# A change to a kernel

A Trainium2 kernel in raw Bass. Each change is traced through the code before it is run; then its result is given, and at the end why.

## The inputs

From the reference program:

~~~python
D_MODEL = 1024
BATCH = 1
SEQ = 256
DEPTH = 1
GRID_W = 64
CTX_LEN = 256
HEAD_DIM = 64
A_HEADS = 4
R_HEADS = 4
R_DK = 64
R_DV = 128
A_QK = A_HEADS * 2 * HEAD_DIM
A_V = A_HEADS * 2 * HEAD_DIM
R_QK = R_HEADS * R_DK
R_V = R_HEADS * R_DV
D_IN = 2 * A_QK + A_V + 2 * R_QK + 2 * R_V
D_MIX = A_V + R_V
Q_BLOCK = 128
RET_CHUNK = 128
ROPE_BASE = 10000.0
N_EXPERTS = 64
N_GROUPS = 8
TOPK_GROUPS = 4
TOP_K = 8
D_EXPERT = D_MODEL // 4
D_SHARED = D_MODEL // 4
ROUTED_SCALE = 2.5
MOE_BLOCK = 128
NORM_EPS = 1e-6
DEPTH_2 = 2
CHUNK = 64
N_EVEN = (DEPTH_2 + 1) // 2
N_ODD = DEPTH_2 // 2
DEEPNORM_ALPHA = (2.0 * DEPTH_2) ** 0.25
DEEPNORM_BETA = (8.0 * DEPTH_2) ** -0.25
D_FF = 2816
N_SUB = 3
LN_EPS = 1e-5
RMS_EPS = 1e-6
NEG_INF = -1e30
A_HEADS_2 = 8
A_HEAD_DIM = 64
A_WIDTH = A_HEADS_2 * A_HEAD_DIM
IDX_HEADS = 8
IDX_DIM = 64
TOPK_MAX = 256
SPARSE_Q_BLOCK = 32
B_HEADS = 4
B_HEAD_DIM = 128
B_WIDTH = B_HEADS * B_HEAD_DIM
CONV_K = 4
EVEN_IN = sum(EVEN_SIZES)
C_HEADS = 16
def setup_inputs(seed=0):
    out = dict(first_inputs(seed))
    for name, value in second_inputs(seed + 1).items():
        if name != "x":
            out[name + "_2"] = value
    return out
def setup_inputs(seed=0):
    import zlib
    import numpy as np
    out = dict(_drawn_inputs(seed))
    spreads = {}
    factors = {'lambda_k1': 8.0,
     'lambda_q2': 8.0,
     'mod_b_2': 3.779,
     'gdn_a_log_2': 8.0,
     'gdn_dt_bias_2': 2.959,
     'gdn_norm_g_2': 8.0,
     'mla_q_norm_g_2': 8.0,
     'mla_kv_norm_g_2': 8.0}
    for name, (base, spread) in spreads.items():
        noise = np.random.default_rng([zlib.crc32(name.encode()), seed]).standard_normal(out[name].shape)
        drawn = base * np.exp(spread * noise) if base else spread * noise
        out[name] = __import__('jax').numpy.asarray(drawn.astype(out[name].dtype))
    for name, factor in factors.items():
        out[name] = (out[name] * factor).astype(out[name].dtype)
    return out
~~~

## The kernel

This version passes the check below. Parts that the changes do not touch are left out, as marked.

~~~python
import math
from contextlib import ExitStack
import numpy as np
import concourse.bass as bass
from concourse import mybir
P = 128
D = 1024
KT = D // P
T = 256
TT = T // P
HALF = 256
N_EXP = 64
# ... lines 13 to 15 left out
SLOT = KT * HALF
# ... lines 17 to 30 left out
FFN_UNITS = D_FF // HALF
# ... lines 32 to 68 left out
def shape_constants():
# ... lines 70 to 88 left out
    for kt in range(2):
# ... lines 90 to 92 left out
    for kt in range(2):
# ... lines 94 to 117 left out
    before = np.concatenate([(kt * P + p)[:, None] < tok[None, :] for kt in range(2)], axis=1).astype(np.float32)
# ... lines 119 to 124 left out
    return {"k_before": before, "k_moe": moe, "k_heads": heads, "k_always": always, "k_dist": dist, "k_dirs": dirs, "k_chunk": chunk, "k_rot": rot}
def build(nc, A, out, h2_rows, moe_rows):
# ... lines 127 to 132 left out
    with ctx:
        sems = {}
        def S(name):
            if name not in sems:
                sems[name] = ctx.enter_context(nc.semaphore(name))
            return sems[name]
        def sb(name, shape, dt=F32):
            return ctx.enter_context(nc.sbuf_tensor(name, shape, dt))
        BIG = sb("ring", [P, 17, SLOT])
# ... lines 142 to 144 left out
        XS = sb("x_streams", [P, 2, KT, T])
        H = sb("h", [P, 2, KT, T])
        SQ = sb("squares", [P, KT, T])
        HID = sb("hidden", [P, 2, 2, T])
        SIL = sb("silu_gate", [P, 2, 2, T])
        GW = sb("expert_weight", [P, 2, T])
# ... lines 151 to 157 left out
        CS = sb("silu_c", [P, 3, KT])
        RW = sb("router_w", [P, KT, N_EXP])
        BC = sb("broadcast_params", [P, 512])
        SM = sb("small", [P, 256])
        AACC = sb("ada_acc", [P, 4, HALF])
        MC = sb("moe_const", [P, 260])
# ... lines 164 to 166 left out
        PS = ctx.enter_context(nc.psum_tensor("ps", [P, 8, 512], F32))
        IDN, ONES = K0[:, 0:128], K0[:, 128:256]
        COS, SIN, SWP = K0[:, 256:512], K0[:, 512:768], K0[:, 768:896]
        AXS = XS[:, 0]
        X = XS[:, 1]
# ... lines 172 to 184 left out
        def small(at, n=1):
# ... lines 186 to 190 left out
        def take(name, bank, full=None, free=None):
# ... lines 192 to 209 left out
        def plan(name, bank, full=None, free=None):
            return settle(take(name, bank, full, free))
        loads = []
        released = []
        def load(view, width, rel):
# ... lines 215 to 223 stand in the diff
            plan(f"pj{j}", j % 3, free=("raw_ready", j + 1))
            plan(f"sw{j}", 3 + j % 2)
        for n in range(2):
# ... lines 227 to 229 left out
        for n in range(12):
# ... lines 231 to 236 left out
            load(A["w_in"][n], SLOT, rel)
        L_ADA, L_PROJ = 0, 8
# ... lines 239 to 255 left out
        def plan_out(tag, w):
            out_loads[tag] = len(loads)
            for n in range(4):
                last_free = {"wout": ("x_ready", 1), "hout": ("residual", 2), "mout": ("residual", 5)}[tag]
                u = plan(f"{tag}{n}", 4 + n, free=last_free if n == 3 else None)
                load(w[n], SLOT, u.full)
        plan_out("wout", A["w_out"])
        plan("ms_second", 0)
        plan("router", 1, free=("router_sigmoid", 1))
# ... lines 265 to 292 left out
        CELL = {part: n for n, part in enumerate(NEED)}
# ... lines 294 to 306 left out
        def plan_units(tag, n, gate, up, down):
# ... lines 308 to 323 left out
            for kind, e in order:
                if kind == "g":
                    load(gate[e], SLOT, uses[f"{tag}_gate{e}"].full)
                elif kind == "u":
                    load(up[e], SLOT, uses[f"{tag}_up{e}"].full)
                else:
                    load(down[e], SLOT, ("units_down", unit0 + e + 1))
            unit0 += n
            ph[tag] = q
        plan("ms_third", 1)
        def plan_ffn(tag, l, s):
            plan_units(tag, FFN_UNITS, A["ffn_gate"][2 * l + s], A["ffn_up"][2 * l + s], A["ffn_down"][2 * l + s])
# ... lines 336 to 354 left out
        hyb_turn = [hyb_slots[:n].count(kind) + 1 for n, kind in enumerate(hyb_slots)]
        L_HYB = len(loads)
        for n, kind in enumerate(hyb_slots):
            turn = hyb_turn[n]
            u = plan(f"hy{n}", n % 4, free=("cin_ready", turn) if kind == "bq" else ("bz_silu", turn) if kind == "bz"
                     else ("hy_copied", 6 + turn if kind == "av" else n + 1))
            load(A["hyb_in"][n], SLOT, u.full)
# ... lines 362 to 404 left out
        plan_out("hout", A["hyb_w_out"])
# ... lines 406 to 411 left out
        for n, w in enumerate([256, 256, 160]):
            u = plan(f"ml{n}", n, free=("latent_copied", n + 1))
            load(A[f"mla_in{n}"], KT * w, u.full)
# ... lines 415 to 421 left out
        for n in range(4):
            load(A["mla_q_up"][n], 3 * 384, uses[f"mq{2 * n + 1}"].full)
# ... lines 424 to 429 left out
        for n in range(2):
            load(A["mla_kv_up"][n], 2 * 1024, uses[f"mv{2 * n + 1}"].full)
        plan_attn("mla", 16)
        plan_out("mout", A["mla_w_out"])
# ... lines 434 to 438 left out
        def slot_view(L, width, kt=KT):
            return WR[:, L % SLOTS, 0:kt * width].rearrange("p (k n) -> p k n", k=kt)
        SQ1 = ar(4096, KT, 512)
# ... lines 442 to 455 left out
        SD = AXS.rearrange("p (s k) t -> p s k t", s=2)
        ATTM = HID[:, :, :, :].rearrange("p a b t -> p (a b) t")
        RETM = U_IN[:, 4:8, :]
        MSQ = ar(13568, KT, T)
        SEL4 = ar(17664, 4, P)
        DIST = SQ[:, :, :].rearrange("p (a k) t -> p a k t", a=2)
        ADROW = [buf[0:2, a].rearrange("p b t -> p (b t)") for buf in (SIL, HID) for a in range(2)]
        ROWS = ar(0, 2, 8, D)
        H2T = SQ[:, :, :].rearrange("p (t a) n -> p t (a n)", t=2)
        halves = lambda x: [x[:, 4 * b:4 * b + 4, :].rearrange("p a n -> p (a n)") for b in range(2)]
        XG = halves(AXS) + halves(U_IN)
        XGT = [MIX[:, 4 * b:4 * b + 4, :].rearrange("p a (c n) -> p a c n", c=2) for b in range(2)]
        YB = [MR[:, 0, 0:D], MR[:, 0, D:2 * D]] + halves(SQ)
# ... lines 469 to 473 left out
        C2_EARLY = SIL[:, :, :, :].rearrange("p a b t -> p (a b t)")
# ... lines 475 to 478 left out
        BEFORE = GW
        C_SLOT, C_ROW0, C_TOK, C_J64, C_J = MC[:, 0:64], MC[:, 64:66], MC[:, 66:68], MC[:, 68:100], MC[:, 100:132]
        C_EROW = MC[0:N_EXP, 132:260]
# ... lines 482 to 510 left out
        RS_, VN, ST = SQ[:, 0:2, :].rearrange("p a t -> p (a t)"), SQ[:, 2:4, :].rearrange("p a t -> p (a t)"), SQ[:, 4:6, :].rearrange("p a t -> p (a t)")
        OT = ar(17136, 4, T)
        OSQ = ar(7680, 4, T)
        L2SQ = SQ[:, :, :]
# ... lines 515 to 568 left out
        ROOT = {n: k + 1 for k, n in enumerate(["first", "heads_a", "heads_r", "second", "third", "l2", "delta", "latent"])}
        block = ctx.enter_context(nc.Block())
        @block.sync
        def _(sp):
            for s in range(2):
                sp.dma_start(XS[:, s].rearrange("p k t -> p (k t)"), A["streams"][s]).then_inc(S("streams_in"), 16)
            sp.dma_start(K0[:, :], A["k_always"][:, :]).then_inc(S("always_in"), 16)
# ... lines 576 to 583 left out
            fetch_all(L_ADA, 20)
            fetch_all(out_loads["wout"], 4)
            def shared(name, dst, slots):
                for slot in slots:
                    wait(sp, released[18 + slot])
                sp.dma_start(dst, A[name]).then_inc(S(f"{name}_in"), 16)
            def base(q, part, *free):
# ... lines 591 to 597 left out
                if part == "down":
                    src = A["exp_down"][2 * q * P:(2 * q + 2) * P, :].rearrange("(e p) n -> p e n", e=2)
                else:
                    expert = 2 * q + (part == "up_b")
                    src = A["exp_up"][expert * P:(expert + 1) * P, :].rearrange("p (a n) -> p a n", a=2)
# ... lines 603 to 644 left out
        def _(pe):
            mm = nc.tensor.matmul
            def weights(L):
                pe.wait_ge(S(f"weights_in{L % SLOTS}"), 16 * (L // SLOTS + 1))
            def open_bank(name):
                u = uses[name]
                if u.prev is not None:
                    wait(pe, u.prev.free)
                return PS[:, u.bank]
# ... lines 654 to 675 stand in the diff
                    pe.wait_ge(S("ada_row_copied"), q // 4 + 1)
                last = nc.tensor.transpose(b[:, 2 * q:2 * q + 2], ADROW[q // 4][:, (q % 4) * P:(q % 4 + 1) * P],
                                           IDN[0:2, 0:2])
            full(last, "ada_col")
            pe.wait_ge(S("h_ready"), 1)
            def swap(j):
                b = open_bank(f"sw{j}")
                pe.wait_ge(S("raw_ready"), j + 1)
# ... lines 684 to 689 stand in the diff
                wide = not (j < 4 or j in (8, 9))
                b = open_bank(f"pj{j}")
                for kt in range(KT):
# ... lines 693 to 698 left out
            for n in range(2):
                L = L_PROJ + 6 + n
                weights(L)
                w = slot_view(L, HALF)
# ... lines 703 to 708 left out
            def token_values(n):
                L = L_PROJ + 8 + n // 2
                weights(L)
                w = slot_view(L, HALF)
                b = open_bank(f"vt{n}")
                for m in range(2):
                    tt = 2 * (n % 2) + m
                    for kt in range(KT):
                        last = mm(b[:, m * HALF:(m + 1) * HALF], H[:, tt // 2, kt, (tt % 2) * P:(tt % 2 + 1) * P], w[:, kt, :],
# ... lines 718 to 734 left out
            def diff_turn(u):
                pe.wait_ge(S("diff_weights"), u + 1)
                b = open_bank(f"dt{u}")
                for kb in range(4):
                    last = nc.tensor.transpose(b[:, kb * P:(kb + 1) * P], PR[:, u % 2, 0, kb * P:(kb + 1) * P], IDN)
# ... lines 740 to 764 left out
            def head_spread(names, sel, row, ready):
                wait(pe, ready)
                for n, name in enumerate(names):
# ... lines 768 to 799 left out
            def project_out(tag, k, norm=None, halves=((0, KT),), between=None, first=None):
                for a, z in halves:
                    wait(pe, ("mix_ready", k) if z == KT else first)
                    for n in range(4):
                        L = out_loads[tag] + n
                        if a == 0:
                            weights(L)
                            open_bank(f"{tag}{n}")
                        w = slot_view(L, HALF)
# ... lines 809 to 825 left out
            def feature_sum(name, src, ready, k):
                pe.wait_ge(S(ready), k)
                b = open_bank(name)
# ... lines 829 to 836 stand in the diff
                for kt in range(KT):
                    last = mm(b[:, tt * N_EXP:(tt + 1) * N_EXP], U_IN[:, kt, tt * P:(tt + 1) * P], RW[:, kt, :],
                              start=kt == 0, stop=kt == KT - 1)
            full(last, "router")
            for n in range(4):
                b = open_bank(f"h2t{n}")
                tt, half = n // 2, n % 2
                for q in range(4):
                    last = nc.tensor.transpose(b[:, q * P:(q + 1) * P], U_IN[:, 4 * half + q, tt * P:(tt + 1) * P], IDN)
                full(last, f"h2t{n}")
            pe.wait_ge(S("shared_up_in"), 16)
            for g, name in enumerate(("sh_gate", "sh_up")):
# ... lines 849 to 856 left out
            mm(b[:, 0:64], BEFORE[:, 0, 0:P], ROUTE_X[:, 0, :], start=True, stop=True)
            mm(b[:, 64:128], BEFORE[:, 0, P:2 * P], ROUTE_X[:, 0, :], start=True, stop=False)
            mm(b[:, 64:128], BEFORE[:, 1, P:2 * P], ROUTE_X[:, 1, :], start=False, stop=True)
# ... lines 860 to 864 left out
            for kt in range(KT):
                b = open_bank(f"sh_y{kt // 2}") if kt % 2 == 0 else b
                for m in range(2):
                    last = mm(b[:, (kt % 2) * T:(kt % 2 + 1) * T], SH_DOWN[:, m, kt * P:(kt + 1) * P], HID[:, 0, m, :],
# ... lines 869 to 883 left out
            for q, src in enumerate((ROUTE_G, ROUTE_D)):
                for tt in range(TT):
                    last = nc.tensor.transpose(b[0:N_EXP, q * T + tt * P:q * T + (tt + 1) * P], src[:, tt, :], IDN)
            full(last, "ov_a")
            b = open_bank("ov_b")
            for tt in range(TT):
                nc.tensor.transpose(b[0:N_EXP, tt * P:(tt + 1) * P], ROUTE_W[:, tt, :], IDN)
            for q, src in enumerate((OV_BEG, OV_END)):
                last = nc.tensor.transpose(b[0:N_EXP, T + q * P:T + (q + 1) * P], src, IDN)
# ... lines 893 to 898 left out
            def gather_in(i):
                bs = [open_bank(f"mx{i}{x}") for x in "ab"]
                pe.wait_ge(S(f"rows_in{i % LOOKAHEAD}"), 16 * (i // LOOKAHEAD + 1))
                for k in range(KT):
                    last = nc.tensor.transpose(bs[k // 4][:, (k % 4) * P:(k % 4 + 1) * P], XG[i % LOOKAHEAD][:, k * P:(k + 1) * P], IDN)
# ... lines 904 to 924 left out
            def hidden_turn(i):
                b = open_bank(f"mh{i}")
                wait(pe, uses[f"mg{i}"].free)
                h = HID[:, i % 2, 0, :].rearrange("p (n m) -> p m n", m=2)
                for m in range(2):
                    last = nc.tensor.transpose(b[:, m * P:(m + 1) * P], h[:, m, :], IDN)
                full(last, f"mh{i}")
            def down(i):
# ... lines 933 to 942 left out
                ht = HID[:, i % 2, 1, :].rearrange("p (m n) -> p m n", m=2)
# ... lines 944 to 967 left out
            for k in range(0, 8, 2):
                wait(pe, back_in(1, k))
                for k in (k, k + 1):
                    for kt in range(KT):
                        mm(y_of(kt)[:, P:2 * P], ROWS[:, 1, k, kt * P:(kt + 1) * P], IDN,
                           start=k == 0 and kt % 2 == 0, stop=k == 7 and kt % 2 == 1)
            pe.wait_ge(S("routed"), ADDED)
            for kt in range(KT):
# ... lines 976 to 982 stand in the diff
                d_at = lambda e: q.L0 + (3 * e + 4 if e < q.n - 1 else 3 * q.n - 1)
                def open_up(e):
# ... lines 985 to 989 left out
                def first_up():
                    parts = open_up(0)
                    for L, u in parts:
                        weights(L)
                    for kt in range(KT):
                        u_ready(phase, kt)
                        for L, u in parts:
                            w = slot_view(L, HALF)
# ... lines 998 to 1002 left out
                def up(e):
                    for L, u in open_up(e):
                        weights(L)
                        w = slot_view(L, HALF)
# ... lines 1007 to 1011 left out
                def down(e, banks, first=False, last_unit=False):
                    w = slot_view(d_at(e), D, 2)
                    for kt in range(2 * banks[0], 2 * banks[-1] + 2):
                        for m in range(2):
                            ins = mm(y_of(kt), w[:, m, kt * P:(kt + 1) * P], HID[:, e % 2, m, :],
                                     start=first and m == 0 and kt % 2 == 0, stop=last_unit and m == 1 and kt % 2 == 1)
                    return ins
                def hidden(e):
                    pe.wait_ge(S("hidden_ready"), q.unit0 + e + 1)
                    weights(d_at(e))
# ... lines 1022 to 1040 left out
            def layer_norm(tag, k, ytag):
                b = open_bank(f"{tag}_sum")
                c = open_bank(f"{tag}_sq")
                for n, bank in enumerate((b, c)):
# ... lines 1045 to 1051 left out
                for kt in (6, 7):
                    pe.wait_ge(S("squared_part"), 4 * k + kt - 7)
                    last = mm(c[:, 0:T], ONES, SQ[:, kt, :], start=False, stop=kt == 7)
                full(last, f"{tag}_sq")
            def u_ready(phase, kt):
                for n, (a, _) in enumerate(GROUPS):
# ... lines 1058 to 1082 left out
            def pair_up(names, L0, phase):
                banks = [open_bank(x) for x in names]
                ws = []
                for n in range(2):
                    weights(L0 + n)
                    ws.append(slot_view(L0 + n, HALF))
                for kt in range(KT):
                    u_ready(phase, kt)
                    for n, b in enumerate(banks):
# ... lines 1092 to 1097 left out
            for n, kind in enumerate(hyb_slots):
# ... lines 1099 to 1102 left out
                L = L_HYB + n
                weights(L)
                w = slot_view(L, HALF)
# ... lines 1106 to 1122 left out
            for tt in range(TT):
                last = nc.tensor.transpose(b[0:4, T + tt * P:T + (tt + 1) * P], s_beta[:, 4 * tt:4 * tt + 4], IDN)
            full(last, "gd_rows")
            for n, name in enumerate(("l2_q", "l2_k")):
# ... lines 1127 to 1129 left out
            for tt in range(TT):
                last = nc.tensor.transpose(b[:, 4 * tt:4 * tt + 4], GRW[:, tt * P:(tt + 1) * P], IDN[0:4, 0:4])
            full(last, "gd_cols")
            pe.wait_ge(S("hy_copied"), 8)
            def attention(tag, heads, score, value, probs, att, beside=None):
# ... lines 1135 to 1155 left out
                for h in range(heads):
                    pe.wait_ge(S("att_weights"), k0 + h + 1)
                    b = open_bank(f"{tag}_t{h}")
                    for kb in range(TT):
                        for qt in range(TT):
                            last = nc.tensor.transpose(b[:, kb * T + qt * P:kb * T + (qt + 1) * P],
                                                       probs[:, h % 2, qt, kb * P:(kb + 1) * P], IDN)
# ... lines 1163 to 1195 left out
            for n in range(2):
                b = open_bank(f"gd_v{n}")
                for m in range(4):
                    h, tt = 2 * n + m // 2, m % 2
                    last = nc.tensor.transpose(b[:, m * P:(m + 1) * P], QKV[:, 8 + h, tt * P:(tt + 1) * P], IDN)
                full(last, f"gd_v{n}")
            b = open_bank("gd_k0")
            for h in range(4):
                last = nc.tensor.transpose(b[:, h * P:(h + 1) * P], QKV[:, 4 + h, 0:P], IDN)
# ... lines 1205 to 1273 left out
            L = L_MLA + 2
            weights(L)
            w = slot_view(L, 160)
# ... lines 1277 to 1299 left out
            for n in range(8):
                L = L_QUP + n // 2
                weights(L)
                w = slot_view(L, 384, 3)
# ... lines 1304 to 1313 left out
            for n in range(2):
                L = L_KVUP + n
                weights(L)
                w = slot_view(L, 1024, 2)
# ... lines 1318 to 1345 left out
        def _(act):
# ... lines 1347 to 1349 left out
            def full(name):
                wait(act, uses[name].full)
                return PS[:, uses[name].bank]
# ... lines 1353 to 1375 stand in the diff
            go(s_tmp[:, 8:16], s_tmp[:, 0:8], ACT.Exp, scale=-1.0).then_inc(S("softplus_exp"), 1)
            act.wait_ge(S("lam_sums"), 1)
            go(s_e, s_e, ACT.Exp).then_inc(S("lam_exp"), 1)
            ctx_copies = 0
            for j in range(12):
                b = full(f"pj{j}")
                wide = not (j < 4 or j in (8, 9))
                if wide:
                    dst = DK[:, j - 4, 0:T] if j < 8 else RK[:, j - 10, 0:T]
                    go(dst, b[:, 0:T], ACT.Copy)
# ... lines 1386 to 1388 left out
                freed(go(RAW[:, j % 2], src, ACT.Copy), f"pj{j}")
# ... lines 1390 to 1394 left out
            def value_copy(n):
                b = full(f"vt{n}")
                dst = (DV if n < 4 else RV)[:, 2 * (n % 2):2 * (n % 2) + 2, ((n // 2) % 2) * HALF:((n // 2) % 2 + 1) * HALF]
                freed(go(dst, b.rearrange("p (a n) -> p a n", a=2), ACT.Copy), f"vt{n}")
# ... lines 1399 to 1408 left out
            def diff_copy(u):
# ... lines 1410 to 1413 left out
                freed(go(AT[:, h % 2, :, qt * P:(qt + 1) * P], b.rearrange("p (k n) -> p k n", k=4), ACT.Copy), f"dt{u}")
            def decay_exps(h):
                if h:
                    act.wait_ge(S("decay_used"), h)
                go(EF, DIST[:, 0], ACT.Exp, scale=s_logg[:, h:h + 1])
# ... lines 1419 to 1425 stand in the diff
                    decay_exps(DECAY_AT.index(u))
                value_copy(u)
                diff_copy(u)
# ... lines 1429 to 1432 left out
            go(C_ROW, C2_EARLY, ACT.Copy).then_inc(S("c_row"), 1)
            act.wait_ge(S("att_mixed"), 1)
            go(MSQ[:, 0:4, :], ATTM, ACT.Square).then_inc(S("heads_squared"), 1)
            decay_exps(3)
            root("heads_a", RR[0:4, 0:T])
            for h in range(4):
                wait(act, uses[f"ro{h}"].free)
                go(MSQ[:, 4 + h, :], RETM[:, h, :], ACT.Square).then_inc(S("heads_squared"), 1)
            root("heads_r", RR[0:4, T:2 * T])
            act.wait_ge(S("x_ready"), 1)
            go(SQ[:, :, :], X, ACT.Square).then_inc(S("squared"), 1)
            root("second", RR[:, 0:T])
            b = full("router")
            freed(go(ROUTE_S, b[:, 0:128].rearrange("p (t e) -> p t e", t=2), ACT.Sigmoid), "router")
            for n in range(4):
                tt, half = n // 2, n % 2
                b = full(f"h2t{n}")
                for kt in range(4):
                    dst = H2T[:, tt, :].rearrange("p (l k h) -> p k h l", l=8, k=8)[:, 4 * half + kt]
                    ins = go(dst, b[:, kt * P:(kt + 1) * P].rearrange("p (h l) -> p h l", l=8), ACT.Copy)
                freed(ins, f"h2t{n}")
            b = full("sh_gate")
            go(SIL[:, 0].rearrange("p a t -> p (a t)"), b, ACT.Silu).then_inc(S("silu_gate"), 1)
            b = full("ov_a")
            freed(go(OV_T[:, 0:2, :], b[0:N_EXP, :].rearrange("p (a t) -> p a t", a=2), ACT.Copy), "ov_a")
            b = full("ov_b")
            go(OV_T[:, 2, :], b[0:N_EXP, 0:T], ACT.Copy)
            freed(go(MIX[0:N_EXP, 7, 0:2], b[0:N_EXP, T:2 * T].rearrange("p (a n) -> p a n", a=2)[:, :, 0], ACT.Copy), "ov_b")
            def xt_copy(i):
# ... lines 1462 to 1464 left out
                freed(go(XGT[i % 2][:, 0:2], b.rearrange("p (a c n) -> p a c n", a=2, c=2), ACT.Copy), f"mx{i}a")
            def silu(i):
# ... lines 1467 to 1469 left out
                go(SIL[:, i % 2, 0, :], b[:, 0:HALF], ACT.Silu).then_inc(S("silu_done"), 1)
            def y_copy(i):
# ... lines 1472 to 1476 left out
                freed(go(YB[i % 4][:, 0:512], b, ACT.Copy), f"my{i}a")
# ... lines 1478 to 1485 left out
            def units(tag):
                q = ph[tag]
                for e in range(q.n):
# ... lines 1489 to 1491 left out
                    go(SIL[:, e % 2].rearrange("p a t -> p (a t)"), PS[:, uses[f"{tag}_gate{e}"].bank], ACT.Silu).then_inc(
                        S("silu_gate"), 1)
            act.wait_ge(S("x_ready"), 2)
            go(SQ[:, :, :], X, ACT.Square).then_inc(S("squared"), 1)
            root("third", RR[:, 0:T])
            def layer_norm(k, tag, ytag):
                act.wait_ge(S("centered"), 2 * k - 1)
                go(SQ[:, 0:4, :], AXS[:, 0:4, :], ACT.Square).then_inc(S("squared_part"), 1)
                wait(act, uses[f"{ytag}2"].free)
                go(SQ[:, 4:6, :], AXS[:, 4:6, :], ACT.Square).then_inc(S("squared_part"), 1)
                act.wait_ge(S("centered"), 2 * k)
                go(SQ[:, 6, :], AXS[:, 6, :], ACT.Square).then_inc(S("squared_part"), 1)
                wait(act, uses[f"{ytag}3"].free)
                go(SQ[:, 7, :], AXS[:, 7, :], ACT.Square).then_inc(S("squared_part"), 1)
# ... lines 1506 to 1509 left out
            def indexer():
                b = full("hy_ik")
                freed(go(IK, b[:, 0:T], ACT.Copy), "hy_ik")
# ... lines 1513 to 1517 left out
            for n, kind in enumerate(hyb_slots):
# ... lines 1519 to 1522 left out
                if kind == "bq":
                    if a == 0:
                        act.wait_ge(S("pads_zero"), 1)
                    freed(go(CIN[:, a:a + 2, 3:259], b, ACT.Copy), f"hy{n}")
                elif kind == "bz":
                    freed(go(BZ[:, a:a + 2, :], b, ACT.Silu), f"hy{n}")
                elif kind == "av":
                    freed(go(AV[:, :, a * P:(a + 2) * P], b, ACT.Copy), f"hy{n}")
                else:
                    freed(go({"aq": AQ, "ak": AK, "iq": IQ}[kind][:, a:a + 2, :], b, ACT.Copy), f"hy{n}")
# ... lines 1533 to 1541 left out
                if n == 13:
                    own("qkv_silu", 6)
                    go(L2SQ, QKV[:, 0:8, :], ACT.Square).then_inc(S("qk_squared"), 1)
            b = full("gd_rows")
            go(GRW, b[0:4, 0:T], ACT.Copy)
            freed(go(GRB, b[0:4, T:2 * T], ACT.Copy), "gd_rows")
            wait(act, uses["l2_k"].free)
            go(RR[0:4, :], RR[0:4, :], ACT.Sqrt).then_inc(S("rinv"), 1)
            def attention(tag, heads, logits, probs, att):
# ... lines 1551 to 1559 left out
                def pair_out(n):
                    b = full(f"{tag}_o{n}")
                    go(MIX[0:64, n, :], b[0:64, 0:T], ACT.Copy)
                    freed(go(MIX[64:128, n, :], b[64:128, T:2 * T], ACT.Copy), f"{tag}_o{n}")
                exps(0)
                exps(1)
                for h in range(heads):
# ... lines 1567 to 1572 left out
                    freed(go(att[:, h % 2].rearrange("p k t -> p (k t)"), b, ACT.Copy), f"{tag}_t{h}")
# ... lines 1574 to 1586 left out
            for l in range(7):
                for n in range(2):
# ... lines 1589 to 1591 left out
                    freed(go(GX[:, 4 * n:4 * n + 4, :].rearrange("p a t -> p (a t)"), b, ACT.Copy), f"gx{l}_{n}")
            b = full("gs_vn0")
            freed(go(VN, b, ACT.Copy), "gs_vn0")
            b = full("gs_s")
            freed(go(ST, b, ACT.Copy), "gs_s")
            b = full("gs_vn1")
            freed(go(VN, b, ACT.Copy), "gs_vn1")
            act.wait_ge(S("delta_out"), 1)
            go(OSQ, OT, ACT.Square).then_inc(S("delta_squared"), 1)
# ... lines 1601 to 1607 left out
            freed(go(CQ[:, 0:2, :], b.rearrange("p (a t) -> p a t", a=2), ACT.Copy), "ml0")
            b = full("ml1")
            go(CQ[:, 2, :], b[:, 0:T], ACT.Copy)
            freed(go(CKV[:, 0, :], b[:, T:2 * T], ACT.Copy), "ml1")
            b = full("ml2")
            go(KRAW[0:C_QK, :], b[0:C_QK, T:2 * T], ACT.Copy)
            freed(go(CKV[:, 1, :], b[:, 0:T], ACT.Copy), "ml2")
            own("latent_copied", 3)
            go(CSQ[:, 0:3, :], CQ, ACT.Square)
            go(CSQ[:, 3:5, :], CKV, ACT.Square).then_inc(S("latent_squared"), 1)
# ... lines 1618 to 1621 left out
            for n in range(8):
# ... lines 1623 to 1625 left out
                freed(go(MRAW[0:C_QK, n % 2, :], b[0:C_QK, :], ACT.Copy), f"mq{n}")
            for n in range(2):
                for m in range(4):
                    b = full(f"mk{4 * n + m}")
                    h = 8 * n + 2 * m
                    freed(go(KTT[0:DH, h:h + 2, :], b[0:DH, :].rearrange("p (a t) -> p a t", a=2), ACT.Copy),
                          f"mk{4 * n + m}")
                for tt in range(TT):
                    b = full(f"mv{2 * n + tt}")
                    freed(go(VV[:, tt, n * 512:(n + 1) * 512], b, ACT.Copy), f"mv{2 * n + tt}")
# ... lines 1636 to 1640 left out
        def _(pool):
            def spread(dst, src, name):
                pool.dma_start(dst, src.to_broadcast([P] + list(src.shape[1:]))).then_inc(S(name), 16)
            pool.dma_start(SM[:, 0:80], A["spread_small"]).then_inc(S("spread_in"), 16)
# ... lines 1645 to 1650 stand in the diff
                if k:
                    pool.wait_ge(S(f"mod_used{slot}"), k)
                pool.dma_start(MR[:, slot, :], src).then_inc(S(f"mod_in{slot}"), 16)
# ... lines 1654 to 1660 stand in the diff
            for m in range(FIRST_MODS):
                mod_load(("first", m), A["mod_w"][0, m])
            def gather(i):
# ... lines 1664 to 1673 left out
            def overflow(k, kind):
                dst, w = (OVER_UP, A["exp_up"]) if kind == "up" else (OVER_DOWN, A["exp_down"])
# ... lines 1676 to 1696 left out
            def ffn_mods(tag):
                l, j0, n = FFN_MODS[tag]
                for a in range(n):
                    mod_load((tag, a), A["mod_w"][l, j0 + a])
# ... lines 1701 to 1719 left out
            pool.dma_start(IKW[:, :, :].rearrange("p k n -> p (k n)"), A["hyb_ikw"]).then_inc(S("ikw_in"), 16)
            pool.dma_start(KCH, A["k_chunk"].rearrange("p (a n) -> p a n", a=9)).then_inc(S("chunk_in"), 16)
            pool.dma_start(HSEL[0:4], A["k_heads"].rearrange("p (a n) -> p a n", a=4)).then_inc(S("heads_in"), 16)
# ... lines 1723 to 1726 left out
            pool.dma_start(KROT, A["k_rot"][:, :]).then_inc(S("rot_in"), 16)
        @block.vector
        def _(dve):
# ... lines 1730 to 1735 left out
            def tell(ins, name, n):
                ins.then_inc(S(name), 1)
                dve.wait_ge(S(name), n)
            def full(name):
                wait(dve, uses[name].full)
                return PS[:, uses[name].bank]
            def freed(ins, name):
                tell(ins, *uses[name].free)
# ... lines 1744 to 1751 left out
            def stt(out_, a, s1, b, op0, op1):
                return V.scalar_tensor_tensor(out=out_, in0=a, scalar=s1, in1=b, op0=op0, op1=op1)
            M, AD, SU = ALU.mult, ALU.add, ALU.subtract
# ... lines 1755 to 1760 stand in the diff
            def abs_of(x):
                link(ts_(t(1), x, -1.0, M))
                tell(tt_(t(0), x, t(1), ALU.max), "softplus_abs", abs_no[0] + 1)
# ... lines 1764 to 1782 left out
            tell(ins, "lam_sums", 1)
# ... lines 1784 to 1786 left out
            for s in range(2):
                dst = SQ1[:, :, s * T:(s + 1) * T]
                dve.wait_ge(S("streams_in"), 32)
                link(tt_(dst, XS[:, s], over(RR[:, s * T:(s + 1) * T], KT), M))
            b = full("ada_col")
            bias = col("ada_b", 0, 16).unsqueeze(2).to_broadcast([P, 16, 2])
# ... lines 1793 to 1803 stand in the diff
            dve.wait_ge(S("lam_exp"), 1)
            link(tt_(s_lam, s_e[:, 1:2], s_e[:, 0:1], SU))
            lam_init = 0.8 - 0.6 * math.exp(0.0)
            link(ts_(s_lam, s_lam, -lam_init, AD))
            def mod_item(key, row, *outs):
# ... lines 1809 to 1811 left out
                for h, dst in enumerate(outs):
# ... lines 1813 to 1818 left out
            def rope(j):
# ... lines 1820 to 1831 left out
                tell(tt_(dst, dst, RTMP, AD), "roped", j + 1)
# ... lines 1833 to 1848 left out
            def diff_max(u):
# ... lines 1850 to 1854 left out
                tell(ts_(s_max[:, k:k + 2], s_max[:, k:k + 2], -0.125, M), "diff_max", u + 1)
# ... lines 1856 to 1858 left out
            def diff_weigh(u):
# ... lines 1860 to 1864 left out
                tell(stt(PR[:, u % 2, 0, :], PR[:, u % 2, 0, :], s_r[:, k:k + 1], PR[:, u % 2, 1, :], M, AD),
# ... lines 1866 to 1870 left out
            def decay_add(h):
                if h >= 2:
                    wait(dve, uses[f"ro{h - 2}"].full)
                tell(tt_(SD[:, h % 2], EF, EB, AD), "decay_used", h + 1)
            def ret_weigh(h):
# ... lines 1876 to 1879 left out
                tell(stt(flat, PS[:, b0:b0 + 2, :].rearrange("p a n -> p (a n)"), 0.125, flat, M, M), "ret_weights", h + 1)
# ... lines 1881 to 1889 left out
            link(V.tensor_copy(SEL4[0:4], IDN[0:4, 0:4].unsqueeze(2).to_broadcast([4, 4, P])))
# ... lines 1891 to 1952 left out
            rms("ms_second", NORM_EPS)
            inverse(RR[:, 0:T], "second")
            link(tt_(SQ[:, :, :], X, over(RR[:, 0:T], KT), M))
# ... lines 1956 to 1962 stand in the diff
            G8 = PICK[:, 0:128].rearrange("p (t g k) -> p t g k", t=2, g=8)
            GS = PICK[:, 128:152].rearrange("p (t k) -> p t k", t=2)
            M8 = PICK[:, 160:176].rearrange("p (t k) -> p t k", t=2)
            GM, GN = (PICK[:, 192 + 16 * a:208 + 16 * a].rearrange("p (t k) -> p t k", t=2) for a in range(2))
            dve.wait_ge(S("router_in"), 48)
# ... lines 1968 to 1988 left out
            tell(ts_(ROUTE_X, ROUTE_X, -2e38, ALU.is_le), "routed", MASKED)
# ... lines 1990 to 2006 left out
            tell(tt_(flat2(HID[:, 0]), flat2(SIL[:, 0]), b, M), "hidden_ready", 1)
# ... lines 2008 to 2018 left out
            def post(k):
# ... lines 2020 to 2031 left out
                tell(ins, "posted", k + 1)
# ... lines 2033 to 2047 left out
            tell(ins, "routed", RANKED)
# ... lines 2049 to 2053 left out
            tell(stt(OV_SEL, C_J[0:N_EXP], OV_LO, OV_TMP, ALU.is_ge, M), "routed", CHOSEN)
# ... lines 2055 to 2074 left out
            def gated(i):
                dve.wait_ge(S("silu_done"), i + 1)
                b = PS[:, uses[f"mg{i}"].bank]
                done(stt(HID[:, i % 2, 0, :], SIL[:, i % 2, 0, :], WS[:, PAIRS[i]:PAIRS[i] + 1], b[:, HALF:2 * HALF], M, M),
                     f"mg{i}")
            def ht_copy(i):
                b = full(f"mh{i}")
                done(V.tensor_copy(HID[:, i % 2, 1, :], b[:, 0:T]), f"mh{i}")
# ... lines 2083 to 2106 left out
            def units(tag):
# ... lines 2108 to 2110 left out
                for e in range(q.n):
# ... lines 2112 to 2115 left out
                    tt_(flat(HID[:, e % 2]), flat(SIL[:, e % 2]), b, M).then_inc(S("hidden_ready"), 1)
# ... lines 2117 to 2136 left out
            rms("ms_third", NORM_EPS)
# ... lines 2138 to 2150 left out
            def new_input(k, src, bias=True):
                for n, (a, z) in enumerate(GROUPS):
# ... lines 2153 to 2157 left out
                    tell(ins, "u_ready", 4 * k + n + 1)
# ... lines 2159 to 2166 left out
            def layer_norm(k, tag, ytag):
# ... lines 2168 to 2178 left out
                tell(tt_(AXS[:, 0:4], AXS[:, 0:4], over(MEAN[:, :], 4), SU), "centered", 2 * k - 1)
# ... lines 2180 to 2184 left out
                for n, src in enumerate((AXS, SQ)):
# ... lines 2186 to 2190 left out
                    tell(tt_(SUMS[n], SUMS[n], src[:, 4:6], AD), "summed", 2 * k - 1 + n)
# ... lines 2192 to 2229 left out
            for n in range(8):
# ... lines 2231 to 2237 left out
                tell(ins, "relu_used", n + 1)
# ... lines 2239 to 2265 left out
            tell(stt(gv, gv, -1.0, over(s_nega, 2), M, M), "gates", 1)
            for c in range(12):
# ... lines 2268 to 2276 left out
                if c % 2:
                    tell(ins, "conv_done", c // 2 + 1)
            for n, name in enumerate(("l2_q", "l2_k")):
# ... lines 2280 to 2294 left out
            def attention(tag, heads, logits, probs, scale, bias, ahead=None, beside=None):
                k0 = att_k0[tag]
                def soft(h):
# ... lines 2298 to 2303 left out
                    tell(ts_(s_max2[:, k:k + 2], s_max2[:, k:k + 2], -1.0, M), "att_max", k0 + h + 1)
# ... lines 2305 to 2308 left out
                for h in range(heads):
# ... lines 2310 to 2313 left out
                    tell(tt_(p_, p_, s_r2[:, k:k + 2].unsqueeze(2).to_broadcast([P, 2, T]), M), "att_weights", k0 + h + 1)
# ... lines 2315 to 2324 left out
            for n in range(2):
# ... lines 2326 to 2331 left out
                if n:
                    tell(ins, "dec_arg", 1)
# ... lines 2334 to 2350 left out
            link(V.tensor_copy(GD, over(IDN, 8)))
            link(V.tensor_copy(GU, over(IDN, 8)))
            def level_mask(l, n):
                h4 = slice(4 * n, 4 * n + 4)
                tell(tt_(GOFF[:, h4], MT[:, h4], over(KCH[:, l, :], 4), M), "inv_masked", 2 * l + n + 1)
# ... lines 2356 to 2458 left out
def tiles(w, width, starts=None):
# ... lines 2460 to 2480 left out
    out["ada_early"] = tiles(ada[:, 0:2 * D], HALF)
# ... lines 2482 to 2526 left out
~~~

## The check

Each version is built for the chip and then run in the instruction-level simulator with its race detector on. The run must end, and the outputs must be finite and agree with the reference within bounds. A version can fail by a data race, a semaphore race, a deadlock, NaN or inf, wrong values, a read of memory that it has not written, or a refusal by the build. The simulator fills memory that was never written with NaN and refuses most reads of bytes that still belong to an earlier tile.

## Change 1, to the kernel above

~~~diff
--- before.py
+++ after.py
@@ -215,9 +215,9 @@
             loads.append((view, width))
             released.append(rel)
         for n in range(4):
-            plan(f"ada_row{n}", 6 + n % 2, full=("ada_slot_done", 2 * n + 2), free=("ada_row_copied", n + 1))
+            plan(f"ada_row{n}", 6 + n % 2, full=("ada_slot_done", n + 1), free=("ada_row_copied", n + 1))
         for n in range(8):
-            load(A["ada_early"][n], SLOT, ("ada_slot_done", n + 1))
+            load(A["ada_early"][n], SLOT, ("ada_slot_done", n // 2 + 1))
         plan("ms_first", 5)
         plan("ada_col", 5)
         for j in range(12):
@@ -654,22 +654,22 @@
             def full(ins, name):
                 ins.then_inc(S(uses[name].full[0]), 1)
             pe.wait_ge(S("always_in"), 16)
-            pe.wait_ge(S("squared"), 2)
+            pe.wait_ge(S("squared"), 1)
+            pe.wait_ge(S("squared_first"), 1)
             b = open_bank("ms_first")
             for kt in range(KT):
                 last = mm(b[:, :], ONES, SQ1[:, kt, :], start=kt == 0, stop=kt == KT - 1)
             full(last, "ms_first")
             pe.wait_ge(S("silu_c"), 1)
-            for n in range(8):
-                L = L_ADA + n
-                if n % 2 == 0:
-                    b = open_bank(f"ada_row{n // 2}")
-                weights(L)
-                w = slot_view(L, HALF)
+            for n in range(4):
+                b = open_bank(f"ada_row{n}")
+                weights(L_ADA + 2 * n)
+                weights(L_ADA + 2 * n + 1)
+                w = [slot_view(L_ADA + 2 * n + e, HALF) for e in range(2)]
                 for kt in range(KT):
-                    last = mm(b[0:2, (n % 2) * HALF:(n % 2 + 1) * HALF], CS[:, 0:2, kt], w[:, kt, :],
-                              start=kt == 0, stop=kt == KT - 1)
-                last.then_inc(S("ada_slot_done"), 1)
+                    for e in range(2):
+                        last = mm(b[64 * e:64 * e + 2, 0:HALF], CS[:, 0:2, kt], w[e][:, kt, :], start=kt == 0, stop=kt == KT - 1)
+                full(last, f"ada_row{n}")
             b = open_bank("ada_col")
             for q in range(16):
                 if q % 4 == 0:
@@ -684,6 +684,8 @@
                 full(mm(b[:, 0:T], SWP, RAW[:, j % 2], start=True, stop=True), f"sw{j}")
             for j in range(12):
                 L = L_PROJ + j // 2
+                if j == 4:
+                    pe.wait_ge(S("h_ready"), 2)
                 if j % 2 == 0:
                     weights(L)
                 w = slot_view(L, HALF)[:, :, (j % 2) * P:(j % 2 + 1) * P]
@@ -829,8 +831,8 @@
                 for kt in range(KT):
                     last = mm(b[:, 0:T], ONES, src[:, kt, :], start=kt == 0, stop=kt == KT - 1)
                 full(last, name)
-            feature_sum("ms_second", SQ, "squared", 3)
-            pe.wait_ge(S("h_ready"), 2)
+            feature_sum("ms_second", SQ, "squared", 2)
+            pe.wait_ge(S("h_ready"), 3)
             pe.wait_ge(S("router_in"), 48)
             b = open_bank("router")
             for tt in range(TT):
@@ -976,7 +978,7 @@
                 last = nc.tensor.transpose(y_of(kt)[:, 0:P], ROWS[:, 0, 0, kt * P:(kt + 1) * P], IDN)
                 if kt % 2:
                     full(last, f"moe_r{kt // 2}")
-            feature_sum("ms_third", SQ, "squared", 4)
+            feature_sum("ms_third", SQ, "squared", 3)
             def units(tag, phase, norm):
                 q = ph[tag]
                 g_at = lambda e: q.L0 + (0 if e == 0 else 3 * e - 1)
@@ -1353,23 +1355,24 @@
             def freed(ins, name):
                 ins.then_inc(S(uses[name].free[0]), 1)
             act.dma_start(COLS[:, :], A["cols"]).then_inc(S("cols_in"), 16)
-            act.dma_start(SQ[:, :, :].rearrange("p a t -> p (a t)"), A["k_dist"][:, :]).then_inc(S("dist_in"), 16)
-            act.dma_start(RW[:, :, :].rearrange("p k n -> p (k n)"), A["router"]).then_inc(S("router_in"), 16)
-            act.dma_start(BEFORE[:, :, :].rearrange("p a n -> p (a n)"), A["k_before"][:, :]).then_inc(S("router_in"), 16)
-            act.dma_start(MC[:, :], A["k_moe"][:, :]).then_inc(S("router_in"), 16)
             act.wait_ge(S("cols_in"), 16)
             c0 = PARAMS["c"][0]
             go(CS[:, :, :], COLS[:, c0:c0 + 24].rearrange("p (j k) -> p j k", j=3), ACT.Silu).then_inc(S("silu_c"), 1)
             act.wait_ge(S("streams_in"), 32)
-            for s in range(2):
-                go(SQ1[:, :, s * T:(s + 1) * T], XS[:, s], ACT.Square).then_inc(S("squared"), 1)
+            go(SQ1[:, :, 0:T], XS[:, 0], ACT.Square).then_inc(S("squared"), 1)
             def root(name, ap):
                 act.wait_ge(S("recip"), ROOT[name])
                 go(ap, ap, ACT.Sqrt).then_inc(S("rinv"), 1)
             root("first", RR[:, :])
             for n in range(4):
                 b = full(f"ada_row{n}")
-                freed(go(ADROW[n], b[0:2, :], ACT.Copy), f"ada_row{n}")
+                for e in range(2):
+                    ins = go(ADROW[n][:, e * HALF:(e + 1) * HALF], b[64 * e:64 * e + 2, 0:HALF], ACT.Copy)
+                freed(ins, f"ada_row{n}")
+            act.dma_start(SQ[:, :, :].rearrange("p a t -> p (a t)"), A["k_dist"][:, :]).then_inc(S("dist_in"), 16)
+            act.dma_start(RW[:, :, :].rearrange("p k n -> p (k n)"), A["router"]).then_inc(S("router_in"), 16)
+            act.dma_start(BEFORE[:, :, :].rearrange("p a n -> p (a n)"), A["k_before"][:, :]).then_inc(S("router_in"), 16)
+            act.dma_start(MC[:, :], A["k_moe"][:, :]).then_inc(S("router_in"), 16)
             act.wait_ge(S("c_row_in"), 16)
             go(C_ROW, C_ROW, ACT.Silu).then_inc(S("c_row"), 1)
             act.wait_ge(S("softplus_abs"), 1)
@@ -1419,7 +1422,7 @@
                 go(EB, DIST[:, 1], ACT.Exp, scale=s_logg[:, 4 + h:5 + h]).then_inc(S("decay_exp"), 1)
             act.wait_ge(S("dist_in"), 16)
             act.wait_ge(S("logg"), 1)
-            act.wait_ge(S("h_ready"), 1)
+            act.wait_ge(S("h_ready"), 2)
             diff_exp(0)
             for u in range(8):
                 if u in DECAY_AT:
@@ -1645,6 +1648,7 @@
             pool.dma_start(BC[:, 0:256], A["spread_lambda"]).then_inc(S("spread_in"), 16)
             pool.dma_start(POSC[:, :], A["position_cols"]).then_inc(S("spread_in"), 16)
             spread(POSI[:, :], A["positions_2"][0:1, :], "spread_in")
+            pool.wait_ge(S("ada_slot_done"), 3)
             spread(C_ROW, A["c_row"], "c_row_in")
             def mod_load(key, src):
                 slot, k = mod_at[key]
@@ -1654,7 +1658,7 @@
             for a in range(ADA_LATE):
                 mod_load(("ada", a), A["ada_late"][a])
                 if a == 1:
-                    pool.wait_ge(S("h_ready"), 1)
+                    pool.wait_ge(S("h_ready"), 2)
                     pool.dma_start(DIRS[:, :, :, :].rearrange("p a b t -> p (a b t)"), A["k_dirs"][:, :]).then_inc(
                         S("dirs_in"), 16)
                     spread(C2_EARLY, A["c2_row"], "c2_row_in")
@@ -1755,6 +1759,8 @@
             def inverse(ap, name):
                 V.reciprocal(ap, ap).then_inc(S("recip"), 1)
                 dve.wait_ge(S("rinv"), ROOT[name])
+            dve.wait_ge(S("streams_in"), 32)
+            tell(V.tensor_tensor(SQ1[:, :, T:2 * T], XS[:, 1], XS[:, 1], ALU.mult), "squared_first", 1)
             dve.wait_ge(S("cols_in"), 16)
             dve.wait_ge(S("spread_in"), 16 * 4)
             t = lambda k: s_tmp[:, 8 * k:8 * k + 8]
@@ -1793,11 +1799,11 @@
             freed(tt_(MODE[:, :, :], b[:, 0:32].rearrange("p (q j) -> p q j", j=2), bias, AD), "ada_col")
             g = col("norm1_g", 0, 8).unsqueeze(2).to_broadcast([P, 8, 2])
             link(stt(MODE[:, 8:16, :], MODE[:, 8:16, :], 1.0, g, AD, M))
-            for s in range(2):
+            for turn, s in enumerate((1, 0)):
                 for kt in range(KT):
                     ins = ts_(H[:, s, kt, :], SQ1[:, kt, s * T:(s + 1) * T], MODE[:, 8 + kt, 1 - s:2 - s], M,
                               MODE[:, kt, 1 - s:2 - s], AD)
-            tell(ins, "h_ready", 1)
+                tell(ins, "h_ready", turn + 1)
             log1p_exp(1)
             link(ts_(t(0), b_dec, 0.0, ALU.min))
             tell(stt(s_logg, t(6), -2.0, t(0), M, AD), "logg", 1)
@@ -1956,7 +1962,7 @@
             link(stt(sc2, MODA[:, 16:24], 1.0, col("norm2_g", 0, 8), AD, M))
             for kt in range(KT):
                 ins = ts_(U_IN[:, kt, :], SQ[:, kt, :], sc2[:, kt:kt + 1], M, MODA[:, 8 + kt:9 + kt], AD)
-            tell(ins, "h_ready", 2)
+            tell(ins, "h_ready", 3)
             dve.wait_ge(S("router_sigmoid"), 1)
             link(tt_(ROUTE_SEL, ROUTE_S, over(b_rbias, 2), AD))
             PICK = HID[:, 1].rearrange("p a t -> p (a t)")
~~~

### Trace

1. Hunks in order.
- Planning: `ada_row{n}` full becomes `("ada_slot_done", n + 1)`. The eight ada loads are released at `n // 2 + 1`. Banks 6 and 7.
- PE start: waits `squared` 1 and `squared_first` 1. The ada loop becomes four rows, writing partitions 0:2 and 64:66, columns 0:256.
- PE projections: `h_ready` 2 before j = 4.
- PE sums: `squared` 3 to 2 and 4 to 3; `h_ready` 2 to 3 before the router.
- ACT: one square instead of two; row copies in two halves; four DMAs (SQ, RW, BEFORE, MC) moved after the row copies.
- ACT before `diff_exp(0)`: `h_ready` 2.
- Pool: `ada_slot_done` 3 before the C_ROW spread; `h_ready` 2 before DIRS.
- DVE: squares XS[:, 1] into SQ1; H written s = 1 first with two `h_ready` steps; second norm tells 3.

2. Ada counts. Each row ends in `full(last, f"ada_row{n}")`, which increments the semaphore named in `uses[...].full`, here `ada_slot_done`. Row 0 gives 1, row 1 gives 2, row 3 gives 4. ACT waits n + 1, so row 2 is copied at 3. Loads 0 and 1 are released at 1, loads 4 and 5 at 3, and loads 6 and 7 at 4. Each pair is read only by its own row, so no slot is released while in use. If the ring were short, load 2 would need count 1, which needs loads 0 and 1 only; there is no cycle.

3. Are all row matmuls complete when the last one increments? For n = 0 the order is kt 0 e 0, kt 0 e 1, up to kt 7 e 1. The Trainium skill (TensorE) states that matmuls complete in program order, column and row tiles included. The increment on kt 7 e 1 therefore covers kt 7 e 0.

4. Do the two groups break each other's accumulation? Both are open in one bank: e = 0 starts at kt 0 on partitions 0:2, then e = 1 starts on 64:66. Under the PSUM page of the Trainium skill, the start flag clears the bank only over the 32-partition quadrants written. Here these are quadrants 0 and 2, so the e = 1 start leaves the e = 0 bits alone. The output start 64 is an allowed column tile, M is 2, N is 256 fp32, and both outputs share row tile 0. The groups do not disturb each other.

5. Bank reuse. Row 2 opens bank 6 after `ada_row_copied` 1, and row 3 opens bank 7 after 2. ACT copies e = 0, then e = 1, and only the second increments. ACT is a strict FIFO, and the increment belongs to its last read of the bank. ADROW[n] is [2, 512]: e = 0 fills 0:256 and e = 1 fills 256:512. The old layout used `(n % 2) * HALF`, the same columns. PE transposes `(q % 4) * P` after `q // 4 + 1`; q = 7 reads 384:512 of row 1 after 2, and q = 15 the same columns of row 3 after 4. The input starts at partition 64 and the output at 0. Both starts are quadrant boundaries, and fp32 reads of PSUM are legal on ACT.

6. SQ1 squares. ACT writes columns 0:T, increment 1. DVE writes T:2T after `streams_in` 32, both inputs XS[:, 1], start partition 0, fp32. `V`, `ALU` and `tell` serve the same engine block, and the new line comes after the printed `tell`. PE waits for both before `mm(b[:, :], ONES, SQ1[:, kt, :])`. DVE's later overwrite of SQ1 follows the `first` root, which depends on `ms_first`, hence on PE's last read. The `squared` total is now 1, then 2 at `x_ready` 1, then 3 at `x_ready` 2; the PE waits 1, 2, 3 agree.

7. Can the added pool wait close a cycle? Before it, pool has issued the four `spread_in` DMAs (SM, BC, POSC, POSI), which is the 64 that DVE needs. PE reaches count 3 with `squared`, `squared_first`, `silu_c`, weights and `ada_row_copied` 1. That last one needs ACT past `root("first")`, which needs DVE's reciprocal. DVE needs `cols_in` and `spread_in`, neither behind the wait. ACT waits `c_row_in` only after its row copies. The softplus exponent stood behind the row copies before as well, and PE does not depend on it for rows 0 to 3. No cycle appears in the printed lines.

8. Moved ACT DMAs. The printed consumers are ACT's `dist_in` 16, before `decay_exps`, and PE's and DVE's `router_in` 48. All come later than the issue point, and none feeds the row copies. Three router DMAs still give 48, each waited at the full total. SQ, RW, GW and MC have no earlier printed reader.

9. Split of H. Turn 0 has s = 1, scale `MODE[:, 8 + kt, 0:1]`, and tells 1. Turn 1 has s = 0, column 1:2, and tells 2. Between them DVE waits on nothing foreign. PE at j = 0 to 3 holds only `h_ready` 1. Do those use stream 0? The rhs lines are left out. However, `wide` is false for j < 4, and for wide j the half 0:T is stored plainly into the context part of DK or RK, so T:2T is the half of X = XS[:, 1]. A narrow projection belonging to X reads H[:, 1], already complete. The first wide one, j = 4, waits for 2. Tiles 8 and 9, and the values, come after that.

10. What else relied on the old `h_ready` 1 meaning that SQ1 is dead? DVE still reads SQ1[:, :, 0:T] during turn 1. ACT can meanwhile copy pj0 and pj1 into RAW[:, j % 2]. Does RAW lie within `ar(4096, KT, 512)`? Its definition is left out; an overlap would race, but nothing printed shows one. DK and RK copies begin at j = 4, after 2. DVE's rope writes follow turn 1 in its own queue. The `diff_exp` wait and DIRS/C2_EARLY waits are raised to 2. C2_EARLY overwrites the SIL rows only after `ada_col`, since H depends on it.

11. PE's waits inside `swap`: `raw_ready` j + 1 comes from ACT. Bank j % 3 reuse at j = 3 needs `raw_ready` 1. ACT reaches pj0 after `softplus_abs` and `lam_sums`, both DVE steps ahead of H. `c_row_in` is issued at ada count 3. No added wait stands in a loop.

12. Later `h_ready`: the second norm tells 3, and PE reads U_IN after 3. DVE's own wait inside `tell` matches. An omitted waiter on the old 2 cannot be excluded from these lines.

13. Weighing: no certain fault was found. The riskiest new access is ACT's RAW write during turn 1, whose address is not printed. The riskiest printed one is the pair of interleaved groups in one bank, closed by `b[64 * e:64 * e + 2, 0:HALF]` landing in separate quadrants. The counts, releases and raised waits are consistent. The forecast is that the version passes, with a data race through RAW as the main remaining risk.

Verdict before the run: it passes the check (chance of passing: 80 in 100).

### Result

The version passed the check. It also gave the right result on a Trainium2 chip.

## Why change 1 passed

A near version failed with a data race:

~~~text
PsumBankConflict: PSUM bank conflict (core 0): PE WRITE(ps) and the earlier PE WRITE(ps) both use PSUM bank 5, partitions 0-31, and nothing orders them: the earlier instruction is PE instruction #74 and engine PE is only synchronized with PE instructions through #40. PSUM collision: two Tensor Engine matmuls from different row tiles (stationary operands at SBUF partitions 0 and 64, tiling mode 32x128) write the same PSUM bank quadrant (partitions 0-127 and 0-127) without ordering. The PE array runs different row tiles of one tiling mode concurrently; on trn2 this is NRT error 1004 (PSUM_COLLISION) at 4 or more fp32 columns per matmul and silently wrong sums at 1-2 columns.
[cut]
~~~

From that version to this one:

~~~diff
--- before.py
+++ after.py
@@ -460,5 +460,5 @@
         SEL4 = ar(17664, 4, P)
         DIST = SQ[:, :, :].rearrange("p (a k) t -> p a k t", a=2)
-        ADROW = [[buf[64 * e:64 * e + 2, a, 0, :] for e in range(2)] for buf in (SIL, HID) for a in range(2)]
+        ADROW = [buf[0:2, a].rearrange("p b t -> p (b t)") for buf in (SIL, HID) for a in range(2)]
         ROWS = ar(0, 2, 8, D)
         H2T = SQ[:, :, :].rearrange("p (t a) n -> p t (a n)", t=2)
@@ -675,7 +675,6 @@
                 if q % 4 == 0:
                     pe.wait_ge(S("ada_row_copied"), q // 4 + 1)
-                e = (q // 2) % 2
-                last = nc.tensor.transpose(b[:, 2 * q:2 * q + 2], ADROW[q // 4][e][:, (q % 2) * P:(q % 2 + 1) * P],
-                                           IDN[64 * e:64 * e + 2, 64 * e:64 * e + 2])
+                last = nc.tensor.transpose(b[:, 2 * q:2 * q + 2], ADROW[q // 4][:, (q % 4) * P:(q % 4 + 1) * P],
+                                           IDN[0:2, 0:2])
             full(last, "ada_col")
             pe.wait_ge(S("h_ready"), 1)
@@ -1369,5 +1368,5 @@
                 b = full(f"ada_row{n}")
                 for e in range(2):
-                    ins = go(ADROW[n][e], b[64 * e:64 * e + 2, 0:HALF], ACT.Copy)
+                    ins = go(ADROW[n][:, e * HALF:(e + 1) * HALF], b[64 * e:64 * e + 2, 0:HALF], ACT.Copy)
                 freed(ins, f"ada_row{n}")
             act.dma_start(SQ[:, :, :].rearrange("p a t -> p (a t)"), A["k_dist"][:, :]).then_inc(S("dist_in"), 16)
~~~

The rule is on a skill page: different column tiles may use one PSUM bank at once, but different row tiles may not, and software must order them. The message names the same rule. The easiest place to break it is the 16 transposes into `ada_col` in bank 5. Each writes all 128 partitions and takes its row tile from the start partition of its operands.

The new row matmuls leave their halves at PSUM partitions 0:2 and 64:66. Here ACT moves both back to partitions 0:2: `go(ADROW[n][:, e * HALF:(e + 1) * HALF], b[64 * e:64 * e + 2, 0:HALF], ACT.Copy)`. Every transpose then reads `ADROW[q // 4][:, (q % 4) * P:(q % 4 + 1) * P]` with `IDN[0:2, 0:2]`, so all use row tile 0 and queue order suffices.

The near version kept the halves at `buf[64 * e:64 * e + 2, a, 0, :]` and used `IDN[64 * e:64 * e + 2, 64 * e:64 * e + 2]`. Its message reports just that: bank 5, stationary operands at SBUF partitions 0 and 64.

The row matmuls are safe for another reason. They contract over full-height operands and differ only in column tile, in separate quadrants, so each start flag spares the other group's bits.

The trace in hindsight. The forecast was right. Step 4 closed the row matmuls' shared bank, row tile included. Step 5 checked columns and counts of the transposes and the start partitions of ACT's copy, but never asked which row tile the transposes use, the risk the near version shows.

Step 11 is false: "No added wait stands in a loop". The PE wait under `if j == 4:` is inside `for j in range(12)` and runs once; the `h_ready` tell, which also waits, now runs twice in the turn loop. Neither closes a cycle.

Steps 9, 10 and 12 rested on left-out lines: the projections' moving operand, RAW's address, and other `h_ready` waiters. The pass settles these doubts for the simulator run, where no race or wrong value was reported.

To carry over. When a change puts matmul results at another start partition and later transposes read them, check that all unordered transposes into one PSUM bank quadrant still take their operands from one row tile.
